# Moving part of the first modulation's partial sums from the Vector engine to GpSimd, with a new scratch buffer, semaphore and start-up order

A Trainium2 kernel in raw Bass, reviewed for correctness before it was run.

## The reference

~~~python
import math
import jax
import jax.numpy as jnp
from jax import lax
import numpy as np
D_MODEL = 1024
BATCH = 1
SEQ = 512
DEPTH = 1
CTX_LEN = 256
GRID_W = 64
EPS = 1e-6
DN_HEADS = 8
DN_DK = 128
DN_DV = 128
DN_QK = DN_HEADS * DN_DK
DN_V = DN_HEADS * DN_DV
DN_CONV = 3
DN_CHUNK = 64
ATTN_HEADS = 8
ATTN_KV_HEADS = 2
ATTN_GROUP = ATTN_HEADS // ATTN_KV_HEADS
ATTN_DH = 128
ATTN_Q = ATTN_HEADS * ATTN_DH
ATTN_KV = ATTN_KV_HEADS * ATTN_DH
Q_BLOCK = 128
ROPE_THETA = 10000.0
ROPE_FREQS = ATTN_DH // 4
FFN_HIDDEN = 2816
FFN_RES_WEIGHT = 0.5
N_MOD = 9
IN_SIZES = (2 * DN_QK + DN_V, DN_V, 4 * DN_HEADS, ATTN_Q, 2 * ATTN_KV, 2 * D_MODEL)
IN_W = 2 * DN_QK + DN_V + DN_V + 4 * DN_HEADS + ATTN_Q + 2 * ATTN_KV + 2 * D_MODEL
kernel_name = 'hybrid_deltanet_gqa_macaron_prefix_block'
def _rmsnorm(x, g):
    xf = x.astype(jnp.float32)
    y = xf * lax.rsqrt(jnp.mean(xf * xf, axis=-1, keepdims=True) + EPS)
    return (y * g.astype(jnp.float32)).astype(x.dtype)
def _l2norm(x):
    xf = x.astype(jnp.float32)
    return xf * lax.rsqrt(jnp.sum(xf * xf, axis=-1, keepdims=True) + EPS)
def _modulate(h, shift, scale):
    return h * (1.0 + scale) + shift
def _ffn_sublayer(x, shift, scale, gate, pre_g, post_g, w_gu, w_down):
    h = _modulate(_rmsnorm(x, pre_g), shift, scale)
    a, b = jnp.split(h @ w_gu, 2, axis=-1)
    y = (jax.nn.silu(a) * b) @ w_down
    return x + FFN_RES_WEIGHT * gate * _rmsnorm(y, post_g)
def _short_conv(u, w):
    l = u.shape[1]
    pad = DN_CONV // 2
    up = jnp.pad(u, ((0, 0), (pad, pad), (0, 0)))
    out = up[:, 0:l] * w[0]
    for j in range(1, DN_CONV):
        out = out + up[:, j:j + l] * w[j]
    return out
def _rope_tables(l, dtype):
    rows = l // GRID_W
    row = jnp.repeat(jnp.arange(rows, dtype=jnp.int32), GRID_W)
    col = jnp.tile(jnp.arange(GRID_W, dtype=jnp.int32), rows)
    pos = jnp.stack([row, col], axis=-1).astype(jnp.float32)
    inv_freq = ROPE_THETA ** (-jnp.arange(ROPE_FREQS, dtype=jnp.float32) / ROPE_FREQS)
    ang = pos[:, :, None] * inv_freq
    return jnp.cos(ang).astype(dtype), jnp.sin(ang).astype(dtype)
def _rope(x, cos, sin):
    xr = x.reshape(*x.shape[:-1], 2, 2, ROPE_FREQS)
    x1, x2 = xr[..., 0, :], xr[..., 1, :]
    c, s = cos[:, None], sin[:, None]
    out = jnp.stack([x1 * c - x2 * s, x2 * c + x1 * s], axis=-2)
    return out.reshape(x.shape)
def _delta_rule(q, k, v, beta, g, s0):
    b, h, l, _ = q.shape
    dv = v.shape[-1]
    n = l // DN_CHUNK
    def chunk(t):
        return jnp.moveaxis(t.reshape(b, h, n, DN_CHUNK, *t.shape[3:]), 2, 0)
    qc, kc, vc, bc, gc = chunk(q), chunk(k), chunk(v), chunk(beta), chunk(g)
    gcum = jnp.cumsum(gc, axis=-1)
    idx = jnp.arange(DN_CHUNK)
    lower_incl = idx[:, None] >= idx[None, :]
    strict = idx[:, None] > idx[None, :]
    decay = jnp.exp(jnp.where(lower_incl, gcum[..., :, None] - gcum[..., None, :], -jnp.inf))
    kb = kc * bc[..., None]
    l_mat = jnp.where(strict, jnp.einsum('nbhid,nbhjd->nbhij', kb, kc) * decay, 0.0)
    rhs = jnp.concatenate([vc * bc[..., None], kb * jnp.exp(gcum)[..., None]], axis=-1)
    sol = lax.linalg.triangular_solve(l_mat, rhs, left_side=True, lower=True, unit_diagonal=True)
    u, w = sol[..., :dv], sol[..., dv:]
    intra = jnp.where(lower_incl, jnp.einsum('nbhid,nbhjd->nbhij', qc, kc) * decay, 0.0)
    q_dec = qc * jnp.exp(gcum)[..., None]
    k_dec = kc * jnp.exp(gcum[..., -1:] - gcum)[..., None]
    chunk_decay = jnp.exp(gcum[..., -1])
    def step(s, xs):
        q_d, k_d, u_c, w_c, a_c, d_c = xs
        v_new = u_c - jnp.einsum('bhcd,bhde->bhce', w_c, s)
        o = jnp.einsum('bhcd,bhde->bhce', q_d, s) + jnp.einsum('bhij,bhje->bhie', a_c, v_new)
        s = s * d_c[..., None, None] + jnp.einsum('bhcd,bhce->bhde', k_d, v_new)
        return s, o
    s_final, o = lax.scan(step, s0, (q_dec, k_dec, u, w, intra, chunk_decay))
    return jnp.moveaxis(o, 0, 2).reshape(b, h, l, dv), s_final
def _flip(t):
    return jnp.flip(t, axis=2)
def _attend(q, k, v):
    b, lq = q.shape[:2]
    qg = q.reshape(b, lq, ATTN_KV_HEADS, ATTN_GROUP, ATTN_DH)
    s = jnp.einsum('bqkgd,bskd->bkgqs', qg, k).astype(jnp.float32) * (ATTN_DH ** -0.5)
    p = jax.nn.softmax(s, axis=-1).astype(v.dtype)
    o = jnp.einsum('bkgqs,bskd->bqkgd', p, v)
    return o.reshape(b, lq, ATTN_Q)
def _block_attention(q, k, v):
    b, l = q.shape[:2]
    nb = l // Q_BLOCK
    qb = jnp.moveaxis(q.reshape(b, nb, Q_BLOCK, ATTN_HEADS, ATTN_DH), 1, 0)
    o = lax.map(lambda blk: _attend(blk, k, v), qb)
    return jnp.moveaxis(o, 0, 1).reshape(b, l, ATTN_Q)
def _mixer_inputs(h, w_in, conv_w, a_log, dt_bias, q_norm, k_norm, rope):
    b, l, _ = h.shape
    split_at = np.cumsum(IN_SIZES)[:-1].tolist()
    qkv, z, ba, q_a, kv_a, gates = jnp.split(h @ w_in, split_at, axis=-1)
    qkv = jax.nn.silu(_short_conv(qkv, conv_w))
    q_d, k_d, v_d = jnp.split(qkv, [DN_QK, 2 * DN_QK], axis=-1)
    q_d = _l2norm(q_d.reshape(b, l, DN_HEADS, DN_DK)) * (DN_DK ** -0.5)
    k_d = _l2norm(k_d.reshape(b, l, DN_HEADS, DN_DK))
    v_d = v_d.reshape(b, l, DN_HEADS, DN_DV).astype(jnp.float32)
    ba = ba.astype(jnp.float32).reshape(b, l, 2, 2, DN_HEADS)
    beta = jax.nn.sigmoid(ba[:, :, 0])
    g = -jnp.exp(a_log.astype(jnp.float32)) * jax.nn.softplus(ba[:, :, 1] + dt_bias.astype(jnp.float32))
    dn = (jnp.swapaxes(q_d, 1, 2), jnp.swapaxes(k_d, 1, 2), jnp.swapaxes(v_d, 1, 2),
          jnp.moveaxis(beta, 1, 3), jnp.moveaxis(g, 1, 3))
    q_a = _rmsnorm(q_a.reshape(b, l, ATTN_HEADS, ATTN_DH), q_norm)
    k_a, v_a = jnp.split(kv_a, 2, axis=-1)
    k_a = _rmsnorm(k_a.reshape(b, l, ATTN_KV_HEADS, ATTN_DH), k_norm)
    v_a = v_a.reshape(b, l, ATTN_KV_HEADS, ATTN_DH)
    if rope is not None:
        q_a = _rope(q_a, *rope)
        k_a = _rope(k_a, *rope)
    return dn, (q_a, k_a, v_a), z, gates
def _merge(o_dn, z, o_at, gates, dn_norm, w_dn_out, w_attn_out, w_out):
    b, l, _ = z.shape
    o = _rmsnorm(jnp.swapaxes(o_dn, 1, 2), dn_norm).astype(z.dtype)
    o = o * jax.nn.silu(z.reshape(b, l, DN_HEADS, DN_DV))
    y_dn = o.reshape(b, l, DN_V) @ w_dn_out
    y_at = o_at @ w_attn_out
    g_dn, g_at = jnp.split(gates, 2, axis=-1)
    return (jax.nn.sigmoid(g_dn) * y_dn + jax.nn.sigmoid(g_at) * y_at) @ w_out
def _mixer(h, hc, w_in, conv_w, a_log, dt_bias, dn_norm, w_dn_out, q_norm, k_norm, w_attn_out, w_out, ctx_out):
    b = h.shape[0]
    rope = _rope_tables(h.shape[1], h.dtype)
    (q_d, k_d, v_d, beta, g), (q_a, k_a, v_a), z, gates = _mixer_inputs(
        h, w_in, conv_w, a_log, dt_bias, q_norm, k_norm, rope)
    (qc_d, kc_d, vc_d, betac, gc), (qc_a, kc_a, vc_a), zc, gatesc = _mixer_inputs(
        hc, w_in, conv_w, a_log, dt_bias, q_norm, k_norm, None)
    s0 = jnp.zeros((b, DN_HEADS, DN_DK, DN_DV), jnp.float32)
    oc_f, s_f = _delta_rule(qc_d, kc_d, vc_d, betac[:, 0], gc[:, 0], s0)
    oc_b, s_b = _delta_rule(_flip(qc_d), _flip(kc_d), _flip(vc_d), _flip(betac[:, 1]), _flip(gc[:, 1]), s0)
    o_f, _ = _delta_rule(q_d, k_d, v_d, beta[:, 0], g[:, 0], s_f)
    o_b, _ = _delta_rule(_flip(q_d), _flip(k_d), _flip(v_d), _flip(beta[:, 1]), _flip(g[:, 1]), s_b)
    o_dn = o_f + _flip(o_b)
    k_all = jnp.concatenate([kc_a, k_a], axis=1)
    v_all = jnp.concatenate([vc_a, v_a], axis=1)
    o_at = _block_attention(q_a, k_all, v_all)
    y = _merge(o_dn, z, o_at, gates, dn_norm, w_dn_out, w_attn_out, w_out)
    if not ctx_out:
        return y, None
    yc = _merge(oc_f + _flip(oc_b), zc, _attend(qc_a, kc_a, vc_a), gatesc, dn_norm, w_dn_out, w_attn_out, w_out)
    return y, yc
def setup_inputs(seed: int = 0) -> dict:
    key = jax.random.key(seed)
    ks = jax.random.split(key, 28)
    f32 = jnp.float32
    def nrm(i, shape, std):
        return std * jax.random.normal(ks[i], shape, f32)
    def gain(i, shape):
        return 1.0 + 0.1 * jax.random.normal(ks[i], shape, f32)
    dt = jnp.exp(jax.random.uniform(ks[15], (DEPTH, 2, DN_HEADS), f32, math.log(1e-3), math.log(1e-1)))
    return {
        'x': nrm(0, (BATCH, SEQ, D_MODEL), 1.0),
        'c': nrm(1, (BATCH, D_MODEL), 1.0),
        'ctx': nrm(2, (BATCH, CTX_LEN, D_MODEL), 1.0),
        'c_ctx': nrm(3, (D_MODEL,), 1.0),
        'w_mod': nrm(4, (DEPTH, D_MODEL, N_MOD * D_MODEL), 0.5 * D_MODEL ** -0.5),
        'b_mod': nrm(5, (DEPTH, N_MOD * D_MODEL), 0.01),
        'ffn1_pre': gain(6, (DEPTH, D_MODEL)),
        'ffn1_post': gain(7, (DEPTH, D_MODEL)),
        'ffn1_w_gu': nrm(8, (DEPTH, D_MODEL, 2 * FFN_HIDDEN), D_MODEL ** -0.5),
        'ffn1_w_down': nrm(9, (DEPTH, FFN_HIDDEN, D_MODEL), FFN_HIDDEN ** -0.5),
        'mix_pre': gain(10, (DEPTH, D_MODEL)),
        'mix_post': gain(11, (DEPTH, D_MODEL)),
        'w_in': nrm(12, (DEPTH, D_MODEL, IN_W), D_MODEL ** -0.5),
        'dn_conv': nrm(13, (DEPTH, DN_CONV, 2 * DN_QK + DN_V), DN_CONV ** -0.5),
        'dn_a_log': jnp.log(jax.random.uniform(ks[14], (DEPTH, 2, DN_HEADS), f32, 1.0, 16.0)),
        'dn_dt_bias': dt + jnp.log(-jnp.expm1(-dt)),
        'dn_out_norm': gain(16, (DEPTH, DN_DV)),
        'w_dn_out': nrm(17, (DEPTH, DN_V, D_MODEL), DN_V ** -0.5),
        'attn_q_norm': gain(18, (DEPTH, ATTN_DH)),
        'attn_k_norm': gain(19, (DEPTH, ATTN_DH)),
        'w_attn_out': nrm(20, (DEPTH, ATTN_Q, D_MODEL), ATTN_Q ** -0.5),
        'w_out': nrm(21, (DEPTH, D_MODEL, D_MODEL), D_MODEL ** -0.5),
        'ffn2_pre': gain(22, (DEPTH, D_MODEL)),
        'ffn2_post': gain(23, (DEPTH, D_MODEL)),
        'ffn2_w_gu': nrm(24, (DEPTH, D_MODEL, 2 * FFN_HIDDEN), D_MODEL ** -0.5),
        'ffn2_w_down': nrm(25, (DEPTH, FFN_HIDDEN, D_MODEL), FFN_HIDDEN ** -0.5),
    }
def reference(x, c, ctx, c_ctx, w_mod, b_mod, ffn1_pre, ffn1_post, ffn1_w_gu, ffn1_w_down,
              mix_pre, mix_post, w_in, dn_conv, dn_a_log, dn_dt_bias, dn_out_norm, w_dn_out,
              attn_q_norm, attn_k_norm, w_attn_out, w_out, ffn2_pre, ffn2_post, ffn2_w_gu, ffn2_w_down):
    cx = ctx
    for i in range(DEPTH):
        last = i == DEPTH - 1
        mod = jnp.split((jax.nn.silu(c) @ w_mod[i] + b_mod[i])[:, None, :], N_MOD, axis=-1)
        mod_c = jnp.split((jax.nn.silu(c_ctx) @ w_mod[i] + b_mod[i])[None, None, :], N_MOD, axis=-1)
        x = _ffn_sublayer(x, mod[0], mod[1], mod[2], ffn1_pre[i], ffn1_post[i], ffn1_w_gu[i], ffn1_w_down[i])
        cx = _ffn_sublayer(cx, mod_c[0], mod_c[1], mod_c[2], ffn1_pre[i], ffn1_post[i], ffn1_w_gu[i], ffn1_w_down[i])
        h = _modulate(_rmsnorm(x, mix_pre[i]), mod[3], mod[4])
        hc = _modulate(_rmsnorm(cx, mix_pre[i]), mod_c[3], mod_c[4])
        y, yc = _mixer(h, hc, w_in[i], dn_conv[i], dn_a_log[i], dn_dt_bias[i], dn_out_norm[i], w_dn_out[i],
                       attn_q_norm[i], attn_k_norm[i], w_attn_out[i], w_out[i], not last)
        x = x + mod[5] * _rmsnorm(y, mix_post[i])
        x = _ffn_sublayer(x, mod[6], mod[7], mod[8], ffn2_pre[i], ffn2_post[i], ffn2_w_gu[i], ffn2_w_down[i])
        if not last:
            cx = cx + mod_c[5] * _rmsnorm(yc, mix_post[i])
            cx = _ffn_sublayer(cx, mod_c[6], mod_c[7], mod_c[8], ffn2_pre[i], ffn2_post[i], ffn2_w_gu[i], ffn2_w_down[i])
    return x
_drawn_inputs = setup_inputs
def setup_inputs(seed=0):
    import zlib
    import numpy as np
    out = dict(_drawn_inputs(seed))
    spreads = {}
    factors = {'b_mod': 3.823,
     'ffn1_post': 3.426,
     'attn_q_norm': 8.0,
     'attn_k_norm': 8.0,
     'ffn2_pre': 2.87,
     'ffn2_post': 3.91,
     'dn_out_norm': 3.493}
    for name, (base, spread) in spreads.items():
        noise = np.random.default_rng([zlib.crc32(name.encode()), seed]).standard_normal(out[name].shape)
        drawn = base * np.exp(spread * noise) if base else spread * noise
        out[name] = jnp.asarray(drawn.astype(out[name].dtype))
    for name, factor in factors.items():
        out[name] = (out[name] * factor).astype(out[name].dtype)
    return out
~~~

## The kernel before

This version passed the check below.

Parts that the change does not touch are left out, as marked.

~~~python
import numpy as np
import concourse.bass as bass
from concourse import mybir
from concourse.alu_op_type import AluOpType as ALU
from contextlib import ExitStack
ACT = mybir.ActivationFunctionType
AX = mybir.AxisListType
F32 = mybir.dt.float32
F32R = mybir.dt.float32r
BF16 = mybir.dt.bfloat16
I32 = mybir.dt.int32
P = 128
D = 1024
KT = D // P
CTX, SEQ = 256, 512
T = CTX + SEQ
NC_CTX, NC_X = CTX // P, SEQ // P
NCH = NC_CTX + NC_X
EPS = 1e-6
H = 8
HKV = 2
DH = 128
HID = 2816 // P
FCH = [8, 8, 6]
RING = 4
N_FFN = 2 * HID + 3 * KT
B_FFN1 = 0
B_LAST1 = B_FFN1 + N_FFN - KT
B_QKV = B_LAST1 + 3 * KT
N_ITEM = HKV + H
B_V = B_QKV + 1 + N_ITEM
B_DN = B_V + HKV
B_MERGE = B_DN + 4 * H
B_OUT = B_MERGE + 4 * KT
B_FFN2 = B_OUT + 2 * KT
B_LAST = B_FFN2 + N_FFN - KT
NBLK = B_LAST + 2 * KT
HALF = SEQ // 2
SQ_AT, FOLD_AT, SS_AT, X_AT = {"o": 24, "f": 40}, {"o": 23, "f": 38}, {"o": 3, "f": 5}, {"o": 24, "f": 40}
RS_AT = {("o", 0): 7, ("x", 0): 8, ("o", 1): 9, ("x", 1): 10, ("f", 0): 11, ("f", 1): 12}
RS1_AT = {("y", 0): 1, ("x", 0): 2, ("y", 1): 3, ("x", 1): 4, ("y", 2): 5, ("x", 2): 6}
N_W = NBLK - 4 * KT
ADD_AT = {i: [(i // 8 - 1, 2 * (i % 8) - 2 + j) for j in range(2)] for i in (9, 10, 11, 12, 17, 18, 19, 20)}
MIX_AT = {15: [(0, 0), (0, 1)], 16: [(0, 2)], 21: [(0, 3)]}
MIX_LATE = (4, 5, 6, 7)
SPLIT_AT = (21, 22)
N_MOD = 72
N_MOD0 = 16
N_BOTH = 40
MOD_ITERS = {("up", 0): 4, ("down", 0): 2, ("up", 1): 4, ("down", 1): 2, ("up", 2): 2, ("down", 2): 0}
MOD0_PAIRS = 6
MOD0_ORDER = [0, 6, 1, 7, 2, 3, 4, 5]
DVE_MOD0 = 6
LEVELS = 7
LOG_SET, SILU_SET, SIGMOID_SET = "natural_log_exp_and_others", "silu_and_others", "sigmoid_and_others"
TRB = (4, 5, 7)
V_PRE1, V_POST1, V_PREM, V_POSTM, V_PRE2, V_POST2 = range(0, 48, 8)
V_BMOD = 48
V_QN, V_KN, V_DN, V_ALOG, V_DT = range(V_BMOD + N_MOD, V_BMOD + N_MOD + 5)
V_C = V_DT + 1
NV = V_C + 2 * KT
G_CONV, G_BETA, G_GC, G_BEG, G_KD, G_DCY = 0, 9, 21, 33, 45, 57
NG = 69
class Blk:
    def __init__(self, base, it, j):
        at = base + j
        self.n = at + it * 4
        w = at - sum(KT for again in (B_LAST1 + KT, B_LAST1 + 2 * KT, B_OUT + KT, B_LAST + KT) if at >= again)
        self.w = w + it * 4
        self.raw = w % RING
        self.load = w // RING + it
        self.pair = at % 2
        self.turn = at // 2 + it * 2
        self.base, self.it, self.j = base, it, j
    def ahead(self, d):
        return Blk(self.base, self.it, self.j + d)
def build(nc, W, WMOD, XT, VEC, CONV, CA, CB, OUT, XS, GR):
    ctx = ExitStack()
    with ctx:
# ... lines 80 to 82 left out
        def sem(name):
            return ctx.enter_context(nc.semaphore(name))
# ... lines 85 to 92 left out
        drv = at("drv", 84, [6, KT, 2])
        silc = at("silc", 84.5, [KT, 2])
        small = at("small", 84.625, [32])
        gall = at("gall", 85, [H, NG])
        cb = at("cb", 87.5, [14 * P + 2 * SEQ])
        w_mod = at("w_mod", 87.5, [2, KT, P])
        ident, ones, tri_le, tri_ge, swap = (ca[:, i, :] for i in range(5))
        tri2 = ca[:, 2:4, :]
        masks = cb[:, 0:14 * P].rearrange("p (d l m) -> p d l m", d=2, l=LEVELS)
        off_mask = masks[:, 0]
        tri_pair = cb[:, LEVELS * P:(2 * LEVELS - 1) * P].bitcast(BF16).rearrange("p (l m n) -> p l m n", m=2, n=P)
        rope_c = cb[:, 14 * P:14 * P + SEQ]
        rope_s = cb[:, 14 * P + SEQ:14 * P + 2 * SEQ]
        X = at("X", 100, [KT, T])
        g_hi = at("g_hi", 124, [8, T], F32R)
        g_lo = at("g_lo", 148, [8, T], F32R)
        Y = at("Y", 172, [KT, T])
        sg = at("sg", 196, [T])
        gt = at("gt", 199, [T])
        w_mod0 = at("w_mod0", 148, [MOD0_PAIRS, 2, KT, P])
        w_first = [at("w_first0", 48, [2, KT, P]), at("w_first1", 72, [2, KT, P])]
        m_part = at("m_part", 203, [4, 2, P])
        m_one = at("m_one", 203, [4, P])
        m0_part = at("m0_part", 196, [4, 2, P])
        m0_row = at("m0_row", 200, [2, 2 * P])
        y_acc = at("y_acc", 95.5, [T])
        n_sq = at("n_sq", 124, [2, T])
        n_each = at("n_each", 136, [4, T])
        n_rs = at("n_rs", 133, [T])
        n_t = at("n_t", 136, [2, T])
        n_t2 = at("n_t2", 142, [2, T])
        n_y = at("n_y", 136, [4, T])
        c_y = [at(f"c_y{i}", (87.5, 124)[i], [2, CTX]) for i in range(2)]
        c_sq = [at(f"c_sq{i}", (89.5, 126)[i], [4, CTX]) for i in range(2)]
        c_t = [at(f"c_t{i}", (93.5, 130)[i], [2, CTX]) for i in range(2)]
        c_rs = at("c_rs", 203, [2, CTX])
        c_u = at("c_u", 205, [2, CTX])
        tail_w = [at(f"tail_w{i}", 142 + 24 * i, [2, FCH[2], P], F32R) for i in range(2)]
        o_at = at("o_at", 100, [H, SEQ])
        q_hi = at("q_hi", 100, [H, SEQ], F32R)
        q_lo = at("q_lo", 116, [H, SEQ], F32R)
        k_hi = at("k_hi", 132, [HKV, T], F32R)
        k_lo = at("k_lo", 138, [HKV, T], F32R)
        a_kc = at("a_kc", 204, [HKV, CTX])
        a_v = at("a_v", 187, [NCH, HKV, P])
        i_raw = [at(f"i_raw{i}", 147 + 16 * i, [T]) for i in range(2)]
        i_sq = [at(f"i_sq{i}", 150 + 16 * i, [T]) for i in range(2)]
# ... lines 140 to 205 left out
        ps = ctx.enter_context(nc.psum_tensor("ps", [P, 8, 512], F32))
        S = {}
# ... lines 208 to 259 left out
        def first_bank(b, j):
            return ps[:, 2 * b.pair + (1 if j < 2 else 0), :]
        def mod0_at(k):
            return w_first[k] if k < 2 else w_mod0[:, k - 2]
        def cols(t_all, t_x, i, k, lo, hi):
# ... lines 265 to 275 left out
        def ffn_parts(b0):
            b, hid = b0, 0
            for c, n in enumerate(FCH):
                yield "up", b, 2 * n, c, hid
                b += 2 * n
# ... lines 281 to 285 left out
        def _(sp):
# ... lines 287 to 289 left out
            def load_mod(i):
                k = MOD0_ORDER[i]
                for u in range(2):
                    sp.dma_start(mod0_at(k)[:, u].rearrange("p k n -> p (k n)"), WMOD[k + KT * u])\
                      .then_inc(s(f"mod0_loaded{k}"), 16)
            for i in range(4):
                sp.dma_start(X[:, 2 * i:2 * i + 2], XTv[:, 2 * i:2 * i + 2]).then_inc(s(f"x_loaded{i}"), 16)
# ... lines 297 to 312 left out
                  .then_inc(w_loaded[slot], 16)
            with sp.Fori(0, N_W // RING - 1, 1) as it:
                for j in range(RING):
                    load(it * RING + (RING + j), j)
            for n in range(N_W // RING * RING, N_W):
                load(n, n % RING)
            for h in range(2):
                for k in range(0, KT, 2):
                    sp.wait_ge(s("x_new"), X_AT["f"] + KT * h + k + 2)
                    sp.dma_start(OUT.rearrange("(k p) t -> p k t", p=P)[:, k:k + 2, xhalf(h)], X2[:, k:k + 2, xhalf(h)])\
                      .then_inc(s("stored"), 16)
            sp.wait_ge(s("stored"), 16 * KT)
        @block.gpsimd
        def _(g):
            g.sem_inc(psum_read[0], 1)
            g.sem_inc(psum_read[1], 1)
            g.sem_inc(s("g_ready"), 1)
            g.sem_inc(s("o_at"), 1)
            g.sem_inc(s("head_done"), 1)
            g.sem_inc(s("ysq_used"), 1)
            Mv = WMOD.rearrange("u p (k n) -> u p k n", k=KT)
            g.wait_ge(s("mod_mm"), 3)
            for u in range(2):
                g.dma_start(w_mod[:, u], Mv[N_MOD0 + u]).then_inc(wmod_loaded[u], 16)
            with g.Fori(0, (N_MOD - N_MOD0) // 2 - 1, 1) as it:
                for u in range(2):
                    g.wait_ge(s("mod_part"), it * 2 + (u + 3))
                    g.dma_start(w_mod[:, u], Mv[bass.ds(it * 2 + (N_MOD0 + 2 + u), 1)].rearrange("b p k n -> p (b k) n"))\
                     .then_inc(wmod_loaded[u], 16)
            g.wait_ge(s("mod_part"), N_MOD - N_MOD0 + 2)
            g.wait_ge(s("ss_ready"), 3)
            g.dma_start(cb[:], CB).then_inc(s("cb_loaded"), 16)
            g.wait_ge(s("h_ready"), 4 * KT)
            g.dma_start(XS, X[:, :, CTX:T]).then_inc(s("x_spilled"), 16)
            g.wait_ge(s("x_spilled"), 16)
            def rows_load(h):
                g.dma_start(g_row[:].rearrange("p d c n -> p (d c n)"),
                            GR[bass.ds(h, 1)].rearrange("b r n -> b (r n)").to_broadcast([P, 2 * NCH * P])).then_inc(s("d_row"), 16)
            def swap_halves(i):
                g.wait_ge(s("at_nrm"), i + 1)
                if i >= 2:
                    g.wait_ge(s("at_rot"), i - 1)
                for q in range(4):
# ... lines 356 to 367 left out
            g.memset(d_up[:], 0.0).then_inc(s("d_up0"), 1)
            g.tensor_scalar(sgn[:], tri2, -2.0, 1.0, ALU.mult, ALU.add).then_inc(s("sgn"), 1)
            def bc(x):
                return x.unsqueeze(2).to_broadcast([P, x.shape[1], P])
            def spread(h):
                g.tensor_tensor(d_t[:].rearrange("p d c n -> p (d c) n"), bc(hn[:, G_GC:G_GC + 12]),
                                g_row[:].rearrange("p d c n -> p (d c) n"), ALU.subtract).then_inc(s("d_diff"), 1)
                g.wait_ge(s("d_diff"), h + 1)
                g.tensor_tensor(d_t[:], d_t[:], sgn[:].unsqueeze(2).to_broadcast([P, 2, NCH, P]), ALU.mult).then_inc(s("d_sgn"), 1)
            def inner(h):
                g.wait_ge(s("d_e1"), h + 1)
                g.tensor_tensor(d_r[:], d_t[:, :, NC_CTX:], tri2.unsqueeze(2).to_broadcast([P, 2, NC_X, P]), ALU.mult)\
                 .then_inc(s("d_tri"), 1)
            def head(h, final):
# ... lines 382 to 387 left out
                def level(lv):
                    g.tensor_tensor(d_s[lv % 2][:], d_l[:, 0], off_mask[:, lv, :].unsqueeze(1).to_broadcast([P, NCH, P]),
                                    ALU.mult).then_inc(s("lvl"), 1)
                g.wait_ge(s("t_set"), h * 3 + 3)
# ... lines 392 to 434 left out
        def _(a):
# ... lines 436 to 440 left out
            def step(b):
                a.wait_ge(s("gemm_done"), b.n + 1)
                if not (isinstance(b.n, int) and b.n + 2 >= NBLK):
                    split(b.ahead(2))
            def read_out(b, dst, seg_list, func=ACT.Copy):
                for lo, hi, sg_ in seg_list:
                    last = a.activation(dst(lo, hi), bank(b, sg_), func)
                last.then_inc(psum_read[b.pair], 1)
            def squares():
                for k in range(KT):
                    if k >= 4:
                        a.wait_ge(s("sq_pair"), k // 2 - 1)
                    if k % 2 == 0:
                        a.wait_ge(s(f"x_loaded{k // 2}"), 16)
                    a.activation(n_each[:, k % 4, :], X[:, k, :], ACT.Square).then_inc(s("sq_ready"), 1)
            def rstd():
                a.wait_ge(s("sq_used"), KT)
                for l, h_, sg_ in segs_all:
                    last = a.activation(n_rs[:, l:h_], ps[:, 4 + sg_, 0:h_ - l], ACT.Ln, bias=eps, scale=1.0 / D)
                last.then_inc(s("ln_ready"), 1)
                a.wait_ge(s("ln_ready"), 1)
                a.activation(n_rs[:], n_rs[:], ACT.Exp, scale=-0.5).then_inc(s("rstd"), 1)
            def mod_row(k):
                a.wait_ge(s("mod_row"), k + 1)
                if k >= 2:
                    a.wait_ge(s("mod_mm"), k - 1)
                a.activation(m0_row[0:2, k % 2, :], ps[0:2, 6 + k % 2, 0:2 * P], ACT.Copy).then_inc(s("mod_rowc"), 1)
            def pre_norm():
                rstd()
                mod_row(0)
                for k in range(KT):
                    if k + 1 < DVE_MOD0:
                        mod_row(k + 1)
                    a.wait_ge(s("nrm_ready"), k + 1)
                    a.wait_ge(s("mod_out"), k + 1)
                    if k >= 2:
                        a.wait_ge(s("h_ready"), k - 1)
                    for l, h_, sg_ in segs_all:
                        last = a.activation(n_t2[:, k % 2, l:h_], n_t[:, k % 2, l:h_], ACT.Identity,
                                            bias=mod[:, k, sg_:sg_ + 1], scale=drv[:, 0, k, sg_:sg_ + 1])
                    last.then_inc(s("h_full"), 1)
                    a.wait_ge(s("h_full"), k + 1)
                    a.activation(h_hi[:, k], n_t2[:, k % 2], ACT.Copy).then_inc(s("h_rounded"), 1)
            def ffn1_square(i):
                if i >= 2:
                    if (i - 2) % KT == KT - 1:
                        a.wait_ge(s("ss_ready"), (i - 2) // KT + 1)
                    else:
                        a.wait_ge(s("ysq_used"), 2 + folded(i - 2))
                a.activation((sg, gt)[i % 2][:, 0:CTX], Y[:, i % KT, part(i // KT)], ACT.Square).then_inc(s("ysq"), 1)
            def ffn1_rstd(of, h):
                rs = c_rs[:, h % 2]
                if of == "y":
# ... lines 494 to 517 left out
            def ffn1_last():
                blks = [Blk(B_LAST1, 0, i) for i in range(3 * KT)]
                for i, blk in enumerate(blks):
                    if i + 2 < KT:
                        split(blks[i + 2])
# ... lines 523 to 632 left out
            a.wait_ge(s("tables_loaded"), 16)
            a.activation(silc[:], vec[:, V_C:V_C + 2 * KT].rearrange("p (k c) -> p k c", c=2), ACT.Silu).then_inc(s("silc"), 1)
            a.preload_act_table_set(LOG_SET)
            squares()
# ... lines 637 to 931 left out
        def _(v):
# ... lines 933 to 969 left out
            def mod_sums(u0, u1, bank_, c0=0):
                bias = vec[:, V_BMOD + u0:V_BMOD + u1].unsqueeze(2).to_broadcast([P, u1 - u0, 2 - c0])
                return v.tensor_tensor(mod[:, u0:u1, c0:], ps[:, bank_, 2 * u0:2 * u1].rearrange("p (u c) -> p u c", c=2)[:, :, c0:],
                                       bias, ALU.add)
            def derive(i, mi, vcol, add, mul, c0=0):
                gain = vec[:, vcol:vcol + KT].unsqueeze(2).to_broadcast([P, KT, 2 - c0])
                return v.scalar_tensor_tensor(drv[:, i, :, c0:], mod[:, 8 * mi:8 * mi + 8, c0:], add if add else mul, gain,
                                              ALU.add if add else ALU.mult, ALU.mult)
            def ffn1_fold(i):
                v.wait_ge(s("ysq"), i + 1)
                v.wait_ge(s("ysq_used"), 2 + folded(i - 1))
                acc = y_acc[:, part(i // KT)]
                v.tensor_tensor(acc, acc, (sg, gt)[i % 2][:, 0:CTX], ALU.add).then_inc(s("ysq_used"), 1)
            def ffn1_scale(h, k):
                n = KT * h + k
# ... lines 985 to 1013 left out
            def ffn1_last():
# ... lines 1015 to 1017 left out
                for i, blk in enumerate(blks):
                    v.wait_ge(s("gemm_done"), blk.n + 1)
                    yk = Y[:, i % KT, part(i // KT)]
                    v.tensor_tensor(yk, yk, bank(blk, int(i >= KT))[:, 0:CTX], ALU.add).then_inc(psum_read[blk.pair], 1)
                    if i + 2 < KT:
                        split(blks[i + 2])
# ... lines 1024 to 1048 left out
            def y_fold(q, i):
                v.wait_ge(s("ysq"), SQ_AT[q] + i + 1)
                v.wait_ge(s("ysq_used"), FOLD_AT[q] + 1 + folded(i - 1))
                v.tensor_tensor(y_acc[:, half(i // KT)], y_acc[:, half(i // KT)], sqb[:, i % 4], ALU.add).then_inc(s("ysq_used"), 1)
            def y_scale(q, h, k):
                n = KT * h + k
# ... lines 1055 to 1059 left out
            def x_add(q, p, h, k):
# ... lines 1061 to 1065 left out
                x = X2[:, k, xhalf(h)]
                v.scalar_tensor_tensor(x, z_y[:, k % 4], drv[:, 2 * p + 1, k, 1:2], x, ALU.mult, ALU.add).then_inc(s("x_new"), 1)
            def n_scale(h, k):
                n = KT * h + k
# ... lines 1070 to 1082 left out
            def last_down():
# ... lines 1084 to 1086 left out
                for i, blk in enumerate(blks):
                    v.wait_ge(s("gemm_done"), blk.n + 1)
                    yk = Y2[:, i % KT, xhalf(i // KT)]
                    v.tensor_tensor(yk, yk, bank(blk, 1)[:, 0:HALF], ALU.add).then_inc(psum_read[blk.pair], 1)
                    if i + 2 < KT:
                        split(blks[i + 2])
# ... lines 1093 to 1098 left out
            def ffn(i, b0, seg_list, mod_from=None):
# ... lines 1100 to 1103 left out
                for kind, b, n, c, hid in ffn_parts(b0):
# ... lines 1105 to 1108 left out
                    def up(it, b=b, c=c, hid=hid, u0=u0):
                        first = i and c == 0 and isinstance(it, int)
                        for j in range(4):
# ... lines 1112 to 1117 left out
                            else:
# ... lines 1119 to 1127 left out
                                if not first:
                                    step(blk)
                                elif j == 1:
                                    split(blk.ahead(4))
                                p_ = it * 2 + j // 2
# ... lines 1133 to 1139 left out
                    def down(it, b=b, c=c, u0=u0):
                        for j in range(4):
                            blk = Blk(b, it, j)
                            step(blk)
                            if c:
                                v.wait_ge(s("gemm_done"), blk.n + 1)
                                for l, h_, sg_ in seg_list:
                                    yk = cols(Y, Y2, i, bass.ds(it * 4 + j, 1), l, h_)
                                    last = v.tensor_tensor(yk, yk, bank(blk, sg_), ALU.add)
                                last.then_inc(psum_read[blk.pair], 1)
                            if u0 is not None and c < 2:
# ... lines 1151 to 1157 left out
                    else:
                        loop(v, n // 4, up if kind == "up" else down, c == 2)
                    if u0 is not None:
                        u0 += 4 * MOD_ITERS[kind, c]
            zero, one, eps, eps_q = (small[:, i:i + 1] for i in range(4))
            v.memset(zero, 0.0)
            v.memset(one, 1.0)
            v.memset(eps, EPS)
            v.memset(eps_q, EPS * DH).then_inc(s("small_set"), 1)
            v.sem_inc(s("mod_fold"), 1)
            v.memset(m_part[:, 2], 0.0).then_inc(s("mod_part"), 1)
            v.memset(m_part[:, 3], 0.0).then_inc(s("mod_part"), 1)
            v.wait_ge(s("tables_loaded"), 16)
            v.tensor_scalar(small[:, 16:24], vec[:, V_BMOD + KT:V_BMOD + 2 * KT], 1.0, None, ALU.add).then_inc(s("bias1"), 1)
            for j in range(KT // 2):
                v.wait_ge(s("sq_ready"), 2 * j + 2)
                if j >= 2:
                    v.wait_ge(s("sq_used"), 2 * j - 2)
                v.tensor_tensor(n_sq[:, j % 2], n_each[:, 2 * j % 4], n_each[:, 2 * j % 4 + 1], ALU.add).then_inc(s("sq_pair"), 1)
            def mod0_part(n):
                u, part = n // 4, n % 4
                k = DVE_MOD0 + u // 2
                if n % 8 == 0:
                    v.wait_ge(s(f"mod0_loaded{k}"), 32)
                for kk in range(2 * part, 2 * part + 2):
                    for c in range(2):
                        acc, w = m0_part[:, u, c, :], mod0_at(k)[:, u % 2, kk, :]
                        if kk == 0:
                            x = v.tensor_scalar(acc, w, silc[:, kk, c:c + 1], None, ALU.mult)
                        else:
                            v.wait_ge(s("mod0_acc"), 14 * u + 2 * kk + c - 1)
                            x = v.scalar_tensor_tensor(acc, w, silc[:, kk, c:c + 1], acc, ALU.mult, ALU.add)
                        if kk < KT - 1:
                            x.then_inc(s("mod0_acc"), 1)
                if n % 8 == 7:
                    x.then_inc(s("mod0_part"), 1)
            v.wait_ge(s("silc"), 1)
            for n in range(3):
                mod0_part(n)
            split(Blk(0, 0, 0))
            split(Blk(0, 0, 1))
            v.wait_ge(s("bias1"), 1)
            v.wait_ge(s("rstd"), 1)
            def low(k):
                v.wait_ge(s("h_rounded"), k + 1)
                v.tensor_tensor(h_lo[:, k], n_t2[:, k % 2], h_hi[:, k].bitcast(F32), ALU.subtract).then_inc(s("h_ready"), 1)
            def scaled(k):
                if k >= 2:
                    v.wait_ge(s("h_full"), k - 1)
                v.tensor_tensor(n_t[:, k % 2], X[:, k], n_rs[:], ALU.mult).then_inc(s("nrm_ready"), 1)
            scaled(0)
            mod0_part(3)
            for k in range(KT):
                v.wait_ge(s("mod_mm"), k + 1)
                v.tensor_scalar(mod[:, k, :], ps[:, 4 + k % 2, 0:2], vec[:, V_BMOD + k:V_BMOD + k + 1], None, ALU.add)
                v.scalar_tensor_tensor(drv[:, 0, k, :], ps[:, 4 + k % 2, 2:4], small[:, 16 + k:17 + k],
                                       vec[:, V_PRE1 + k:V_PRE1 + k + 1].to_broadcast([P, 2]), ALU.add, ALU.mult).then_inc(s("mod_out"), 1)
                if k + 1 < KT:
                    scaled(k + 1)
                low(k)
                for n in range(4 + 3 * k, min(4 + 3 * k + 3, 16)):
                    mod0_part(n)
            ffn(0, B_FFN1, segs_all, 0)
            v.wait_ge(s("cb_loaded"), 16)
            v.memset(bx[:], 0.0).then_inc(s("ba_bx"), 1)
            def item_norm(i):
                v.wait_ge(s("at_rs"), i + 1)
                if i >= 2:
                    v.wait_ge(s("at_swap"), 64 * (i - 1))
                raw_, rs_, gain = i_raw[i % 2], i_rs[i % 2], vec[:, V_KN:V_KN + 1] if i < HKV else vec[:, V_QN:V_QN + 1]
                o_ = CTX if i < HKV else 0
                if i < HKV:
                    v.scalar_tensor_tensor(a_kc[:, i], raw_[:, 0:CTX], gain, rs_[:, 0:CTX], ALU.mult, ALU.mult)
                v.scalar_tensor_tensor(i_n[i % 2][:], raw_[:, o_:o_ + SEQ], gain, rs_[:, o_:o_ + SEQ], ALU.mult, ALU.mult)\
                 .then_inc(s("at_nrm"), 1)
            def item_rotate(i):
                if i == HKV:
                    v.wait_ge(s("x_spilled"), 16)
                if i:
                    v.wait_ge(s("at_rot"), i)
                    v.wait_ge(s("at_hi"), i)
                v.wait_ge(s("at_nrm"), i + 1)
# ... lines 1240 to 1242 left out
                v.wait_ge(s("at_t2"), i + 1)
                v.tensor_tensor(a_t1[:], a_t1[:], a_t2[:], ALU.add).then_inc(s("at_sum"), 1)
            def item_low(i):
                v.wait_ge(s("at_hi"), i + 1)
# ... lines 1247 to 1253 left out
            def gates_abs():
                blk = Blk(B_QKV, 0, 0)
                v.wait_ge(psum_read[blk.pair], blk.turn + 2)
                v.wait_ge(s("ba_bx"), 1)
                v.tensor_scalar(ba[32:48, :], ba[32:48, :], vec[32:48, V_DT:V_DT + 1], None, ALU.add).then_inc(s("ba_abs"), 1)
                v.wait_ge(s("ba_abs"), 1)
                v.scalar_tensor_tensor(bt[32:48, 0, :], ba[32:48, :], -1.0, ba[32:48, :], ALU.mult, ALU.max)\
                 .then_inc(s("ba_abs"), 1)
                v.wait_ge(s("ba_e"), 1)
                v.tensor_scalar(bx[0:16, :], bt[0:16, 0, :], 1.0, None, ALU.add)
            def gates_softplus():
                v.wait_ge(s("ba_e"), 4)
                v.scalar_tensor_tensor(bt[32:48, 1, :], ba[32:48, :], 0.0, bt[32:48, 0, :], ALU.max, ALU.add)\
                 .then_inc(s("ba_v"), 1)
                v.wait_ge(s("ba_v"), 1)
# ... lines 1269 to 1371 left out
            def dn_head(h, final):
# ... lines 1373 to 1392 left out
                for gr in range(3):
# ... lines 1394 to 1396 left out
                    v.wait_ge(s("t_off"), h * 3 + gr + 1)
                    v.tensor_tensor(x, x, ident.unsqueeze(1).to_broadcast([P, 2, P]), ALU.add).then_inc(s("t_set"), 1)
                def masked(i):
                    lv, gr = i // 3 + 1, i % 3
                    v.wait_ge(s("sv_t"), h * 21 + (i + 1))
                    v.tensor_tensor(d_w[:, gr].rearrange("p (m c) n -> p m c n", m=2),
                                    ps[:, TRB[gr], 0:2 * P].rearrange("p (c n) -> p c n", c=2).unsqueeze(1).to_broadcast([P, 2, 2, P]),
                                    tri_pair[:, lv - 1].unsqueeze(2).to_broadcast([P, 2, 2, P]), ALU.mult).then_inc(s("sv_w"), 1)
                def attn_mul(d):
                    v.wait_ge(s("d_kq"), h + 1)
# ... lines 1407 to 1413 left out
                for gr in range(3):
                    v.wait_ge(s("sv_t"), h * 21 + 18 + gr + 1)
                    v.tensor_tensor(d_w[:, gr].rearrange("p (d c) n -> p d c n", d=2),
                                    ps[:, TRB[gr], 0:2 * P].rearrange("p (c n) -> p c n", c=2).unsqueeze(1).to_broadcast([P, 2, 2, P]),
                                    tri2.unsqueeze(2).to_broadcast([P, 2, 2, P]), ALU.mult).then_inc(s("sv_r"), 1)
                v.wait_ge(psum_read[Blk(B_DN, h, 4).pair], Blk(B_DN, h, 4).turn + 2)
                step(Blk(B_DN, h, 4))
# ... lines 1421 to 1428 left out
                def new_state(t):
                    for d in range(2):
# ... lines 1431 to 1434 left out
                        else:
                            v.scalar_tensor_tensor(d_st[:, d], d_st[:, d], hc[:, G_DCY + 6 * d + c:G_DCY + 6 * d + c + 1],
                                                   ps[:, 4 + d, 2 * P:3 * P], ALU.mult, ALU.add).then_inc(s("sc_st"), 1)
                v.wait_ge(s("d_vb"), h * 2 + 2)
                for t in range(NCH):
# ... lines 1440 to 1470 left out
            dn_head(H - 1, True)
            def gated(blk, dst, i):
                gate = blk.ahead(-2)
                v.wait_ge(psum_read[gate.pair], gate.turn + 2)
                v.wait_ge(s("gemm_done"), blk.n + 1)
                v.tensor_tensor(dst[:], bank(blk, 1), m_s[:, i, :], ALU.mult).then_inc(psum_read[blk.pair], 1)
            def merged(it):
                v.wait_ge(psum_read[Blk(B_MERGE, it, 3).pair], Blk(B_MERGE, it, 3).turn + 2)
                v.tensor_tensor(m_b[:], m_a[:], m_b[:], ALU.add).then_inc(s("merged"), 1)
                v.wait_ge(s("m_rounded"), it + 1)
                v.tensor_tensor(m_lo[:, bass.ds(it, 1), :].rearrange("p a n -> p (a n)"), m_b[:],
# ... lines 1482 to 1537 left out
        def _(pe):
            def mm(out, lhsT, rhs, start=True, stop=True):
                return pe.matmul(out, lhsT, rhs, start=start, stop=stop)
            def add(out, lhsT, rhs):
                return pe.matmul(out, lhsT, rhs, start=False, stop=True, skip_group_check=True)
            def gemm(b, hi, lo, seg_list, kt=KT, off=0, ready=None):
# ... lines 1544 to 1580 left out
            def ffn1_y_sum(h, last):
# ... lines 1582 to 1585 left out
                else:
                    pe.wait_ge(s("ysq"), KT * (h + 1))
                    mm(out_, ones, (sg, gt)[(KT - 1) % 2][:, 0:CTX], False, True).then_inc(s("ss_ready"), 1)
            def ffn1_x_sum(h, k):
                pe.wait_ge(s("sq_ready"), KT + KT * h + k + 1)
                mm(ps[:, 6 + h % 2, 0:CTX], ones, c_sq[h // 2][:, k % 4], k == 0, k == KT - 1).then_inc(s("sq_used"), 1)
            def ffn1_last():
                for n in range(3 * KT):
# ... lines 1594 to 1638 left out
            def y_sum(q, h):
# ... lines 1640 to 1642 left out
                pe.wait_ge(s("ysq"), SQ_AT[q] + KT * (h + 1))
                mm(out_, ones, sqb[:, (KT * h + KT - 1) % 4], False, True).then_inc(s("ss_ready"), 1)
            def x_sum(h, k):
                pe.wait_ge(s("sq_ready"), 4 * KT + KT * h + k + 1)
                mm(ps[:, 6 + h, 0:HALF], ones, z_sq[:, k % 2], k == 0, k == KT - 1).then_inc(s("sq_used"), 1)
            def first_slice(b, j, h, k):
                if h == 0 and k == 0:
# ... lines 1650 to 1684 left out
            def ffn(i, b0, seg_list, mod_from=None):
                u0 = mod_from
                pairs = i * HID
                for kind, b, n, c, hid in ffn_parts(b0):
# ... lines 1689 to 1691 left out
                    if kind == "up":
                        def body(it, b=b, u0=u0, c=c):
# ... lines 1694 to 1697 left out
                            for j in range(4):
# ... lines 1699 to 1702 left out
                                if u0 is not None and c == 1 and j == 0 and isinstance(it, int):
                                    fold_both(it, u0, 1)
                                elif u0 is not None and c and j == 0:
                                    fold_x(it, u0)
                    else:
# ... lines 1708 to 1713 left out
                                if u0 is not None and c == 1 and j == 0:
                                    fold_x(it, u0)
                    if kind == "up" and (c == 0 or u0 is not None and c == 1):
                        body(0)
                        with pe.Fori(1, n // 4, 1) as it:
                            body(it)
                    else:
                        loop(pe, n // 4, body)
                    if u0 is not None:
                        u0 += 4 * MOD_ITERS[kind, c]
            pe.wait_ge(s("silc"), 1)
            pe.wait_ge(s("ca_loaded"), 16)
            sum_squares()
            def mod_row(k):
                pe.wait_ge(s(f"mod0_loaded{k}"), 32)
                if k >= 2:
                    pe.wait_ge(s("mod_rowc"), k - 1)
                for j in range(KT):
                    last = mm(ps[0:2, 6 + k % 2, 0:2 * P], silc[:, j, :], mod0_at(k)[:, :, j, :], j == 0, j == KT - 1)
                last.then_inc(s("mod_row"), 1)
            def mod_columns(k):
                if k < DVE_MOD0:
                    pe.wait_ge(s("mod_rowc"), k + 1)
                else:
                    pe.wait_ge(s("mod0_part"), k - DVE_MOD0 + 1)
                if k >= 2:
                    pe.wait_ge(s("mod_out"), k - 1)
                for i in range(2):
                    if k >= DVE_MOD0:
                        for c in range(2):
                            last = mm(ps[:, 4 + k % 2, 2 * i + c:2 * i + c + 1], m0_part[:, 2 * (k - DVE_MOD0) + i, c, :], ones[:, 0:1])
                        continue
                    last = mm(ps[:, 4 + k % 2, 2 * i:2 * i + 2], m0_row[0:2, k % 2, P * i:P * i + P], ident[0:2, 0:2])
                last.then_inc(s("mod_mm"), 1)
            for k in range(KT):
                if k < DVE_MOD0:
                    mod_row(k)
                if k >= 1:
                    if k == 1:
                        pe.wait_ge(s("rstd"), 1)
                    mod_columns(k - 1)
                if k >= 2:
                    pair_slice(Blk(B_FFN1, 0, 0), k - 2, segs_all, 0)
            mod_columns(KT - 1)
            for k in range(KT - 2, KT + 1):
                pair_slice(Blk(B_FFN1, 0, 0), k, segs_all, 0)
            ffn(0, B_FFN1, segs_all, 0)
            def item_sum(i):
                pe.wait_ge(s("at_sq"), i + 1)
                if i:
                    pe.wait_ge(s("at_ln"), i)
                if i < HKV:
                    mm(ps[:, 4, 0:CTX], ones, i_sq[i % 2][:, 0:CTX])
                    mm(ps[:, 5, :], ones, i_sq[i % 2][:, CTX:T]).then_inc(s("at_ss"), 1)
                else:
                    mm(ps[:, 4 + i % 2, :], ones, i_sq[i % 2][:, 0:SEQ]).then_inc(s("at_ss"), 1)
            def gates_tokens():
                pe.wait_ge(s("ba_bx"), 2)
# ... lines 1772 to 1774 left out
            def gates_sums():
                pe.wait_ge(s("ba_bg"), 1)
                mm(ps[:, 6, 288:336], tri_le, bg[:, :, 32:40])
                mm(ps[:, 6, 336:384], tri_ge, bg[:, :, 40:48])
                mm(ps[:, 6, 384:480], ones, bg[:, :, 32:48]).then_inc(s("ba_sum"), 1)
            def gates_rows():
                pe.wait_ge(s("ba_x"), 3)
# ... lines 1782 to 1801 left out
            def scores(i):
                n, t = i // 4, i % 4
                if i >= 2:
                    pe.wait_ge(s("at_p"), i - 1)
                for x, (q, kk) in enumerate(((q_hi, k_hi), (q_hi, k_lo), (q_lo, k_hi))):
                    for k in range(2):
                        last = mm(ps[:, 4 + 2 * (i % 2) + k, 0:384], q[:, n, P * t:P * t + P],
# ... lines 1809 to 1855 left out
            def dn_head(h, final):
# ... lines 1857 to 1859 left out
                mm(ps[:, 5, 0:CTX], ones, d_sq[:, SEQ:SEQ + CTX])
                mm(ps[:, 6, :], ones, d_sq[:, SEQ + CTX:]).then_inc(s("d_ss"), 1)
                dn_gemm(h, 3)
                off = [c * P + (2 if c >= NC_CTX else 0) for c in range(NCH)]
# ... lines 1864 to 1991 left out
                pe.wait_ge(s("od_sq"), h + 1)
                mm(ps[:, 7, :], ones, d_os[:]).then_inc(s("od_ss"), 1)
                piece(Blk(B_DN, h, 6), next_value, 3 * KT)
                pe.wait_ge(s("od_copy"), h + 1)
# ... lines 1996 to 2017 left out
ORDER = [list(range(NCH)), list(range(NC_CTX))[::-1] + list(range(NC_CTX, NCH))[::-1]]
def _constants():
# ... lines 2020 to 2039 left out
    pos = np.stack([np.repeat(np.arange(SEQ // 64), 64), np.tile(np.arange(64), SEQ // 64)]).astype(np.float32)
# ... lines 2041 to 2047 left out
def _tiles(w):
    K, N = w.shape
# ... lines 2050 to 2061 left out
def layout(i):
# ... lines 2063 to 2071 left out
    W = np.concatenate(_ffn_blocks(i["ffn1_w_gu"][0], i["ffn1_w_down"][0])
# ... lines 2073 to 2084 left out
    return dict(W=W, WMOD=_tiles(i["w_mod"][0]), XT=np.concatenate([i["ctx"][0], i["x"][0]]).T,
                VEC=vec, CONV=conv, CA=ca, CB=cb)
def kernel(**inputs):
# ... lines 2088 to 2091 left out
    args = [nc.dram_tensor(k, a.shape, F32, kind="ExternalInput").ap() for k, a in arrays.items()]
    out = nc.dram_tensor("out", [D, SEQ], F32, kind="ExternalOutput").ap()
    spill = nc.dram_tensor("x_spill", [P, KT, SEQ], F32, kind="Internal").ap()
    rows = nc.dram_tensor("g_rows", [H, 2 * NCH, P], F32, kind="Internal").ap()
# ... lines 2096 to 2099 left out
~~~

## The change

The first 16 modulation units are computed before the first FFN. Pairs 0 to 5 go through TensorE rows, and pairs 6 and 7 were accumulated on the Vector engine. The change gives pair 6 to the otherwise idle GpSimd, as one broadcast multiply and a three-step tree add per unit and condition. The Vector engine keeps only pair 7, so its pre-norm chain should start sooner. The products sit in `m0_prod`, laid over the space that `w_mod` fills later.

~~~diff
--- before.py
+++ after.py
@@ -49,9 +49,9 @@
 N_BOTH = 40
 MOD_ITERS = {("up", 0): 4, ("down", 0): 2, ("up", 1): 4, ("down", 1): 2, ("up", 2): 2, ("down", 2): 0}
 MOD0_PAIRS = 6
 MOD0_ORDER = [0, 6, 1, 7, 2, 3, 4, 5]
-DVE_MOD0 = 6
+PE_MOD0 = 6
 LEVELS = 7
 LOG_SET, SILU_SET, SIGMOID_SET = "natural_log_exp_and_others", "silu_and_others", "sigmoid_and_others"
 TRB = (4, 5, 7)
 V_PRE1, V_POST1, V_PREM, V_POSTM, V_PRE2, V_POST2 = range(0, 48, 8)
@@ -114,8 +114,9 @@
         m_part = at("m_part", 203, [4, 2, P])
         m_one = at("m_one", 203, [4, P])
         m0_part = at("m0_part", 196, [4, 2, P])
         m0_row = at("m0_row", 200, [2, 2 * P])
+        m0_prod = at("m0_prod", 87.5, [2, KT, P])
         y_acc = at("y_acc", 95.5, [T])
         n_sq = at("n_sq", 124, [2, T])
         n_each = at("n_each", 136, [4, T])
         n_rs = at("n_rs", 133, [T])
@@ -330,8 +331,18 @@
             g.sem_inc(s("o_at"), 1)
             g.sem_inc(s("head_done"), 1)
             g.sem_inc(s("ysq_used"), 1)
             Mv = WMOD.rearrange("u p (k n) -> u p k n", k=KT)
+            g.wait_ge(s("silc"), 1)
+            g.wait_ge(s(f"mod0_loaded{PE_MOD0}"), 32)
+            for n in range(4):
+                u, c, prod = n // 2, n % 2, m0_prod[:, n % 2]
+                g.tensor_tensor(prod, mod0_at(PE_MOD0)[:, u], silc[:, :, c].unsqueeze(2).to_broadcast([P, KT, P]), ALU.mult)\
+                 .then_inc(s("g0_acc"), 1)
+                for i, w in enumerate((4, 2, 1)):
+                    g.wait_ge(s("g0_acc"), 4 * n + i + 1)
+                    dst = prod[:, 0:w] if w > 1 else m0_part[:, u, c:c + 1]
+                    g.tensor_tensor(dst, prod[:, 0:w], prod[:, w:2 * w], ALU.add).then_inc(s("g0_acc"), 1)
             g.wait_ge(s("mod_mm"), 3)
             for u in range(2):
                 g.dma_start(w_mod[:, u], Mv[N_MOD0 + u]).then_inc(wmod_loaded[u], 16)
             with g.Fori(0, (N_MOD - N_MOD0) // 2 - 1, 1) as it:
@@ -468,9 +479,9 @@
             def pre_norm():
                 rstd()
                 mod_row(0)
                 for k in range(KT):
-                    if k + 1 < DVE_MOD0:
+                    if k + 1 < PE_MOD0:
                         mod_row(k + 1)
                     a.wait_ge(s("nrm_ready"), k + 1)
                     a.wait_ge(s("mod_out"), k + 1)
                     if k >= 2:
@@ -1175,26 +1186,24 @@
                     v.wait_ge(s("sq_used"), 2 * j - 2)
                 v.tensor_tensor(n_sq[:, j % 2], n_each[:, 2 * j % 4], n_each[:, 2 * j % 4 + 1], ALU.add).then_inc(s("sq_pair"), 1)
             def mod0_part(n):
                 u, part = n // 4, n % 4
-                k = DVE_MOD0 + u // 2
-                if n % 8 == 0:
+                k = KT - 1
+                if n == 0:
                     v.wait_ge(s(f"mod0_loaded{k}"), 32)
                 for kk in range(2 * part, 2 * part + 2):
                     for c in range(2):
-                        acc, w = m0_part[:, u, c, :], mod0_at(k)[:, u % 2, kk, :]
+                        acc, w = m0_part[:, 2 + u, c, :], mod0_at(k)[:, u, kk, :]
                         if kk == 0:
                             x = v.tensor_scalar(acc, w, silc[:, kk, c:c + 1], None, ALU.mult)
                         else:
                             v.wait_ge(s("mod0_acc"), 14 * u + 2 * kk + c - 1)
                             x = v.scalar_tensor_tensor(acc, w, silc[:, kk, c:c + 1], acc, ALU.mult, ALU.add)
                         if kk < KT - 1:
                             x.then_inc(s("mod0_acc"), 1)
-                if n % 8 == 7:
+                if n == 7:
                     x.then_inc(s("mod0_part"), 1)
             v.wait_ge(s("silc"), 1)
-            for n in range(3):
-                mod0_part(n)
             split(Blk(0, 0, 0))
             split(Blk(0, 0, 1))
             v.wait_ge(s("bias1"), 1)
             v.wait_ge(s("rstd"), 1)
@@ -1205,18 +1214,17 @@
                 if k >= 2:
                     v.wait_ge(s("h_full"), k - 1)
                 v.tensor_tensor(n_t[:, k % 2], X[:, k], n_rs[:], ALU.mult).then_inc(s("nrm_ready"), 1)
             scaled(0)
-            mod0_part(3)
             for k in range(KT):
                 v.wait_ge(s("mod_mm"), k + 1)
                 v.tensor_scalar(mod[:, k, :], ps[:, 4 + k % 2, 0:2], vec[:, V_BMOD + k:V_BMOD + k + 1], None, ALU.add)
                 v.scalar_tensor_tensor(drv[:, 0, k, :], ps[:, 4 + k % 2, 2:4], small[:, 16 + k:17 + k],
                                        vec[:, V_PRE1 + k:V_PRE1 + k + 1].to_broadcast([P, 2]), ALU.add, ALU.mult).then_inc(s("mod_out"), 1)
                 if k + 1 < KT:
                     scaled(k + 1)
                 low(k)
-                for n in range(4 + 3 * k, min(4 + 3 * k + 3, 16)):
+                for n in range(2 * k, min(2 * k + 2, 8)):
                     mod0_part(n)
             ffn(0, B_FFN1, segs_all, 0)
             v.wait_ge(s("cb_loaded"), 16)
             v.memset(bx[:], 0.0).then_inc(s("ba_bx"), 1)
@@ -1731,23 +1739,25 @@
                 for j in range(KT):
                     last = mm(ps[0:2, 6 + k % 2, 0:2 * P], silc[:, j, :], mod0_at(k)[:, :, j, :], j == 0, j == KT - 1)
                 last.then_inc(s("mod_row"), 1)
             def mod_columns(k):
-                if k < DVE_MOD0:
+                if k < PE_MOD0:
                     pe.wait_ge(s("mod_rowc"), k + 1)
+                elif k == PE_MOD0:
+                    pe.wait_ge(s("g0_acc"), 16)
                 else:
-                    pe.wait_ge(s("mod0_part"), k - DVE_MOD0 + 1)
+                    pe.wait_ge(s("mod0_part"), 1)
                 if k >= 2:
                     pe.wait_ge(s("mod_out"), k - 1)
                 for i in range(2):
-                    if k >= DVE_MOD0:
+                    if k >= PE_MOD0:
                         for c in range(2):
-                            last = mm(ps[:, 4 + k % 2, 2 * i + c:2 * i + c + 1], m0_part[:, 2 * (k - DVE_MOD0) + i, c, :], ones[:, 0:1])
+                            last = mm(ps[:, 4 + k % 2, 2 * i + c:2 * i + c + 1], m0_part[:, 2 * (k - PE_MOD0) + i, c, :], ones[:, 0:1])
                         continue
                     last = mm(ps[:, 4 + k % 2, 2 * i:2 * i + 2], m0_row[0:2, k % 2, P * i:P * i + P], ident[0:2, 0:2])
                 last.then_inc(s("mod_mm"), 1)
             for k in range(KT):
-                if k < DVE_MOD0:
+                if k < PE_MOD0:
                     mod_row(k)
                 if k >= 1:
                     if k == 1:
                         pe.wait_ge(s("rstd"), 1)
~~~

## The check

The check is the build for the chip, then a run in the instruction-level simulator with its race detector on. The run must end, and the outputs must be finite and agree with the reference within bounds. The ways it can end:

A. it passes
B. a data race: two accesses to the same memory (SBUF, PSUM or DRAM) that nothing orders, a PSUM bank conflict among them
C. a semaphore race: a wait that different increments can meet, or an increment or clear that is not ordered with a wait and can change what the wait sees
D. deadlock or hang: instructions wait on each other for ever, whether the build finds the cycle, the simulator stops, or the run times out
E. NaN or inf turns up in an output or on the way
F. wrong values: finite, but they differ from the reference by more than the check allows
G. a read of memory that was never written or still holds another tile's data, or an access out of bounds
H. the build refuses the kernel: no space, an operand or instruction that the hardware rules do not allow, or a check of the builder such as low-precision accumulation
I. the chip stops the program with an error

## The review, before the run

**Reuse of `m0_prod` by the `w_mod` loads (least trusted).** `m0_prod` is `at("m0_prod", 87.5, [2, KT, P])`, 8 KiB at 87.5 to 95.5. `w_mod` has the same address and shape, so `w_mod[:, u]` covers exactly `m0_prod[:, u]`. GpSimd reads and writes `m0_prod`, then issues the two loads after `g.wait_ge(s("mod_mm"), 3)`.

- Half 0: its last reader is n=2, i=2, which is increment 12. For n=3, GpSimd waits for 13, 14 and 15, so this read is known to be complete.
- Half 1: its last reader is n=3, i=2. It reads `prod[:, 0:1]` and `prod[:, 1:2]` into `m0_part[:, 1, 1:2]` and makes increment 16. The last wait GpSimd makes on `g0_acc` is 4*3+2+1 = 15, and that wait comes before this add is issued.
- `mod_mm` >= 3 only says that `mod_columns(2)` finished. The `g0_acc` >= 16 wait is in `mod_columns(6)`, which makes the seventh increment. TensorE therefore carries no ordering back to GpSimd.

Nothing shown orders that final read before the DMA write into `w_mod[:, 1]`, apart from both sitting on the GpSimd queue. A DMA moves its bytes asynchronously. The Trainium skill's GPSIMD Engine Reference says consecutive Pool instructions are not a barrier between the eight cores, and that completion only holds back what waits on the semaphore. A wait for `g0_acc` >= 16, or for `mod_mm` >= 7, before the loads would close this. Values would probably survive, since the add covers 128 elements and a DMA has a long first-byte latency. A detector that goes by ordering can still report it.

**Dependencies inside the GpSimd chain.** Each n makes four increments. The waits 4n+1, 4n+2 and 4n+3 cover the multiply and the first two adds before their readers. The n=2 multiply overwrites half 0 after a wait for 7, and n=0 finished at 4. The n=3 multiply overwrites half 1 after a wait for 11, and n=1 finished at 8. Both are safe.

**`m0_part`.** GpSimd writes units 0 and 1. The Vector engine writes units 2 and 3 through `m0_part[:, 2 + u, c, :]`. TensorE reads `2 * (k - PE_MOD0) + i`, so pair 6 takes 0 and 1, and pair 7 takes 2 and 3. The waits are `g0_acc` 16 and `mod0_part` 1, with exactly 16 and 1 increments. Later use of this space as `sg` and `gt` follows the end of the first GEMM, which follows both column steps on TensorE.

**Weights for pair 6.** `mod0_at(6)` is `w_mod0[:, 4]`, at 180 to 188, under `Y`. GpSimd waits for 32, which is both 16-count loads. `Y` is written only after a GEMM that comes after `mod_columns(6)`, so these reads are ordered.

**Vector engine.** `range(2 * k, min(2 * k + 2, 8))` gives parts 0 to 7 over k = 0 to 3 and nothing afterwards. The `mod0_acc` wait is 14u + 2kk + c - 1, with 14 increments per unit, and it still names the earlier add into the same accumulator. The increment at n=7 follows every add in order.

**Deadlock.** GpSimd needs only `silc` and a load before it can produce 16 increments. The Vector engine finishes part 7 after k=3, which needs `mod_mm` 4 and not `mod_columns(7)`. The initial `sem_inc` calls still come first. No cycle was found.

**Shapes and numerics.** `silc[:, :, c]` broadcasts to [P, KT, P], and the final destination is [P, 1, P]. All operands are fp32 in SBUF, which GpSimd may access. The tree changes only rounding order. Every `prod` slice is written before it is read.

**Other users of 87.5 to 95.5.** `cb` and `c_y`, `c_sq` and `c_t` slot 0 come much later. Nothing shown is live there at the start.

The pass case rests on the detector treating a DMA as ordered behind earlier GpSimd compute merely by queue position. The code supplies no semaphore edge for it.

Chances: A 0.31, B 0.60, C 0.02, D 0.02, E 0.01, F 0.01, G 0.01, H 0.02, I 0.00.

Forecast: B

## The result

The version failed with a data race.

~~~text
RaceCondition: Single-core race (core 0)
WRITE(w_mod_62) without proper synchronization with prior op READ(m0_prod_76) which is Pool instruction #21, but this WRITE is only synchronized with Pool instructions through #20. The current op is SDMA packets on SWDGE queue 0 (qPoolDynamic) engines 0,1,2,3,4,5,6,7,8,9,10,11,12,13,14,15 (#1 on engine 0).
Prior Instruction I-310 :  PL TensorTensor wait:S[g0_acc]>=15 out=[dt.float32@m0_part_74_set+384:[[1024, 128], [1, 128]]] in=[dt.float32@m0_prod_76_set+1024:[[2048, 128], [1, 128]], dt.float32@m0_prod_76_set+1152:[[2048, 128], [1, 128]]] op=AluOpType.add  update:S[g0_acc]++1
Current Instruction I-313 :  PL DMACopy out=[dt.float32@w_mod_62_set+1024:[[2048, 128], [1, 1024]]] in=[dt.float32@WMOD_set+2228224:[[1024, 128], [1, 1024]]] queue=qPoolDynamic mode=Copy oob_is_err=True cce_op=AluOpType.bypass single_packet=False ant_dge_precooked=False  update:S[wmod_loaded1]+=16
~~~

## The repair

A later version passed the same check. Against the failing version:

~~~diff
--- before.py
+++ after.py
@@ -336,18 +336,19 @@
             g.wait_ge(s(f"mod0_loaded{PE_MOD0}"), 32)
             for n in range(4):
                 u, c, prod = n // 2, n % 2, m0_prod[:, n % 2]
                 g.tensor_tensor(prod, mod0_at(PE_MOD0)[:, u], silc[:, :, c].unsqueeze(2).to_broadcast([P, KT, P]), ALU.mult)\
                  .then_inc(s("g0_acc"), 1)
                 for i, w in enumerate((4, 2, 1)):
                     g.wait_ge(s("g0_acc"), 4 * n + i + 1)
                     dst = prod[:, 0:w] if w > 1 else m0_part[:, u, c:c + 1]
                     g.tensor_tensor(dst, prod[:, 0:w], prod[:, w:2 * w], ALU.add).then_inc(s("g0_acc"), 1)
+            g.wait_ge(s("g0_acc"), 16)
             g.wait_ge(s("mod_mm"), 3)
             for u in range(2):
                 g.dma_start(w_mod[:, u], Mv[N_MOD0 + u]).then_inc(wmod_loaded[u], 16)
             with g.Fori(0, (N_MOD - N_MOD0) // 2 - 1, 1) as it:
                 for u in range(2):
                     g.wait_ge(s("mod_part"), it * 2 + (u + 3))
                     g.dma_start(w_mod[:, u], Mv[bass.ds(it * 2 + (N_MOD0 + 2 + u), 1)].rearrange("b p k n -> p (b k) n"))\
                      .then_inc(wmod_loaded[u], 16)
             g.wait_ge(s("mod_part"), N_MOD - N_MOD0 + 2)
~~~

## Why

**The fault.** `m0_prod` and `w_mod` are the same bytes under two names. The change adds `m0_prod = at("m0_prod", 87.5, [2, KT, P])`, and `w_mod = at("w_mod", 87.5, [2, KT, P])` was already there. So `w_mod[:, 1]` covers `m0_prod[:, 1]` exactly.

GpSimd runs the loop `for n in range(4)`. Each n makes four `g0_acc` increments: one multiply and three adds, so 16 in all. The last wait in the loop is `g.wait_ge(s("g0_acc"), 4 * n + i + 1)` with n=3 and i=2, which is 15. After that wait the last add is issued. It reads `prod[:, 0:1]` and `prod[:, 1:2]` of half 1 and makes increment 16.

Next come `g.wait_ge(s("mod_mm"), 3)` and the two loads `g.dma_start(w_mod[:, u], Mv[N_MOD0 + u])`. The wait on `mod_mm` is met by TensorE's third column step, k=2. TensorE asks for `g0_acc` 16 only in the k=6 step, `elif k == PE_MOD0`, whose increment is the seventh. So nothing tells GpSimd that increment 16 has happened before the loads start.

**The message.**
- I-310 waits for `g0_acc` >= 15. It reads `m0_prod` at element offsets 1024 and 1152, and writes `m0_part` at 384. Half 1 starts at KT*P = 1024, its second block is 128 further on, and u=1, c=1 of `m0_part` is 256 + 128 = 384. This is the n=3, i=2 add.
- I-313 writes `w_mod` at offset 1024 from `WMOD` at 2228224. That is 17 * 131072, unit `N_MOD0 + 1`, so it is the u=1 load.
- "only synchronized with Pool instructions through #20" fits a queue that has waited for the 15th increment and not for the 16th.

The u=0 load does not appear in the message, which fits the counts. The last reader of half 0 is n=2, i=2, increment 12, and n=3 waits for 13 and more.

**The repair.** One line, `g.wait_ge(s("g0_acc"), 16)`, stands between the loop and the loads. Only the 16 GpSimd instructions of this loop increment `g0_acc`, as far as the printed code shows. The value 16 therefore means that the last add has completed, its reads included. The loads are issued only after that.

This cures the fault, because it adds the missing order and does not hide an access from the detector. It cannot hang, since all 16 increments come from instructions earlier in the same queue and none of them waits for a load into `w_mod`. No other line of the program changes, and the repaired version passed the same check. So the rest of the move to GpSimd holds up in that check: the split of `m0_part`, the Vector engine's eight parts, and TensorE's waits.

**Not settled.** The detector stopped the failing run at this pair, so that run does not say whether the values would have been right. Waiting for `mod_mm` >= 7 would by the printed code also give the order, since the k=6 step waits for `g0_acc` 16; not run. Moving `m0_prod` to space that no early load reuses is another way; not run, and free space is not shown.

## On a chip

It is not settled whether it does harm: should the load land on half 1 while a Q7 core still has its share of the last add to read, it would give a wrong sum in `m0_part[:, 1, 1:2]` and so a wrong scale value for pair 6 in the c=1 condition; the shift, from u=0, is not touched. The Trainium skill's GPSIMD Engine Reference says that completion holds back only what waits on the semaphore and not the next Pool instruction, but it shows no such case with a DMA. The add is short and a DMA issued from GpSimd takes about 1 µs to its first byte (DMA: Bandwidth & Descriptors), so any harm may be rare; no chip run is shown.

## The review in hindsight

The review named the fault and the right letter. The deciding step was to number the `g0_acc` increments and compare the last wait with the last increment: "the last wait GpSimd makes on `g0_acc` is 4*3+2+1 = 15, and that wait comes before this add is issued". It then checked that the only other wait, `mod_mm` >= 3, carries nothing back, because TensorE's own wait for 16 comes only in the step that makes the seventh increment. It also separated half 0, which is covered, from half 1, which is not. The tool's offsets confirm that split. The first cure it proposed is the line the repair adds.

The 0.31 left on a pass rested on queue position alone ordering the load behind the add. The loop itself speaks against that: GpSimd waits on its own `g0_acc` before every add, so the code already treats its own queue order as insufficient.

## What to carry to other kernels

When a change lays a scratch buffer over space that a later DMA fills, find the last reader and the last writer of each part of the scratch. Number their increments and check that a wait for at least the later number stands before the DMA is issued. In a chain where every step waits for the step before, the final step is covered by no wait inside the chain, so the count stops one short. A wait on another engine's semaphore helps only if that engine had already waited, directly or through others, for the final step when it made the increment.
